# A change to a kernel

A Trainium2 kernel in Tile. Each change is traced through the code before it is run; then its result is given, and at the end why.

## The inputs

From the reference program:

~~~python
D_MODEL = 1024
BATCH = 1
SEQ = 512
DEPTH = 1
GLA_HEADS = 4
GLA_DK = D_MODEL // 8
GLA_DV = D_MODEL // 4
GLA_RANK = 16
GLA_TAU = 16.0
GLA_CHUNK = 64
SWA_HEADS = 16
SWA_KV_HEADS = 2
SWA_HEAD_DIM = 64
SWA_WINDOW = 128
ROPE_DIM = SWA_HEAD_DIM // 4
ROPE_THETA = 500000.0
D_FF = -((-8 * D_MODEL) // (3 * 256)) * 256
GLA_QK = GLA_HEADS * GLA_DK
GLA_V = GLA_HEADS * GLA_DV
SWA_Q = SWA_HEADS * SWA_HEAD_DIM
SWA_KV = SWA_KV_HEADS * SWA_HEAD_DIM
SPLIT_SIZES = (GLA_QK, GLA_QK, GLA_V, GLA_V, GLA_RANK, SWA_Q, SWA_KV, SWA_KV, D_MODEL, D_MODEL)
D_IN = sum(SPLIT_SIZES)
SPLIT_POINTS = tuple(int(s) for s in np.cumsum(SPLIT_SIZES)[:-1])
DEEPNORM_ALPHA = (2.0 * DEPTH) ** 0.25
DEEPNORM_BETA = (8.0 * DEPTH) ** -0.25
LN_EPS = 1e-5
RMS_EPS = 1e-6
kernel_name = 'hybrid_gla_swa_sink_gated_deepnorm'
_drawn_inputs = setup_inputs
def setup_inputs(seed: int = 0) -> dict:
    key = jax.random.key(seed)
    ks = jax.random.split(key, 18)
    f32 = jnp.float32
    L = DEPTH
    def nrm(k, shape, fan_in, scale=1.0):
        return jax.random.normal(k, shape, f32) * (scale * fan_in ** -0.5)
    def gain(k, shape):
        return 1.0 + 0.02 * jax.random.normal(k, shape, f32)
    def bias(k, shape, s=0.02):
        return s * jax.random.normal(k, shape, f32)
    x = jax.random.normal(ks[0], (BATCH, SEQ, D_MODEL), f32)
    offset = jax.random.randint(ks[1], (BATCH, 1), 0, 1024, dtype=jnp.int32)
    positions = offset + jnp.arange(SEQ, dtype=jnp.int32)[None, :]
    return {
        'x': x,
        'positions': positions,
        'w_in': nrm(ks[2], (L, D_MODEL, D_IN), D_MODEL),
        'w_decay_up': nrm(ks[3], (L, GLA_RANK, GLA_QK), GLA_RANK),
        'b_decay': bias(ks[4], (L, GLA_QK), 0.1),
        'gla_norm_g': gain(ks[5], (L, GLA_DV)),
        'w_branch_a': nrm(ks[6], (L, GLA_V, D_MODEL), GLA_V),
        'w_branch_b': nrm(ks[7], (L, SWA_Q, D_MODEL), SWA_Q),
        'sinks': 0.5 * jax.random.normal(ks[8], (L, SWA_HEADS), f32),
        'w_out': nrm(ks[9], (L, D_MODEL, D_MODEL), D_MODEL, DEEPNORM_BETA),
        'ln1_g': gain(ks[10], (L, D_MODEL)),
        'ln1_b': bias(ks[11], (L, D_MODEL)),
        'w_ffn_gate': nrm(ks[12], (L, D_MODEL, D_FF), D_MODEL),
        'w_ffn_up': nrm(ks[13], (L, D_MODEL, D_FF), D_MODEL),
        'w_ffn_down': nrm(ks[14], (L, D_FF, D_MODEL), D_FF, DEEPNORM_BETA),
        'ln2_g': gain(ks[15], (L, D_MODEL)),
        'ln2_b': bias(ks[16], (L, D_MODEL)),
    }
def setup_inputs(seed=0):
    import zlib
    import numpy as np
    out = dict(_drawn_inputs(seed))
    spreads = {}
    factors = {'w_decay_up': 3.239,
     'b_decay': 7.814,
     'gla_norm_g': 22.529,
     'sinks': 200.0,
     'ln1_g': 2.799,
     'ln1_b': 2.708,
     'ln2_g': 23.417,
     'ln2_b': 23.384,
     'w_branch_b': 3.981}
    for name, (base, spread) in spreads.items():
        noise = np.random.default_rng([zlib.crc32(name.encode()), seed]).standard_normal(out[name].shape)
        drawn = base * np.exp(spread * noise) if base else spread * noise
        out[name] = __import__('jax').numpy.asarray(drawn.astype(out[name].dtype))
    for name, factor in factors.items():
        out[name] = (out[name] * factor).astype(out[name].dtype)
    return out
~~~

## The kernel

This version passes the check below. Parts that the changes do not touch are left out, as marked.

~~~python
import math
from contextlib import ExitStack, nullcontext
import concourse.bass as bass
import concourse.tile as tile
from concourse import mybir
from concourse.masks import make_identity
from concourse._compat import with_exitstack
F32 = mybir.dt.float32
F32R = mybir.dt.float32r
I32 = mybir.dt.int32
AF = mybir.ActivationFunctionType
ALU = mybir.AluOpType
AX = mybir.AxisListType
P = 128
T = 512
D = 1024
NK = D // P
NT = T // P
FF = 2816
NF = FF // P
RANK = 16
DK = 128
DV = 256
HD = 64
ALPHA = 2.0 ** 0.25
LN_EPS = 1e-5
RMS_EPS = 1e-6
TAU = 16.0
NEG = -3.0e38
C_QA, C_KA, C_VA, C_RA, C_DL = 0, 512, 1024, 2048, 3072
C_QB, C_KB, C_GA, C_GB = 3088, 4112, 4368, 5392
@with_exitstack
def tile_decoder_layer(
    ctx: ExitStack,
    tc: tile.TileContext,
    x: bass.AP,
    positions: bass.AP,
    w_in: bass.AP,
    w_decay_up: bass.AP,
    b_decay: bass.AP,
    gla_norm_g: bass.AP,
    w_branch_a: bass.AP,
    w_branch_b: bass.AP,
    sinks: bass.AP,
    w_out: bass.AP,
    ln1_g: bass.AP,
    ln1_b: bass.AP,
    w_ffn_gate: bass.AP,
    w_ffn_up: bass.AP,
    w_ffn_down: bass.AP,
    ln2_g: bass.AP,
    ln2_b: bass.AP,
    rope: bass.AP,
    out: bass.AP,
):
# ... lines 56 to 70 stand in the diff
        return psum.tile([P, 512], F32, tag="mm", name=name)
    def ps_at(name):
        return psum.tile([P, 512], F32, tag="at", name=name)
    xv, ov = x[0], out[0]
    wi = w_in[0]
    def cols(w, c0, n=256):
        v = w.rearrange("(k p) c -> p k c", p=P)
        return [v[:, k : k + 1024 // n, c0 : c0 + n] for k in range(0, NK, 1024 // n)]
    def rows(w, k0, nk, c0):
        v = w.rearrange("(k p) c -> p k c", p=P)
        return [v[:, k : k + 2, c0 : c0 + 512] for k in range(k0, k0 + nk, 2)]
    units = []
    index = {}
    def plan(key, srcs):
        index[key] = (len(units), len(srcs), srcs[0].shape[2])
        for s in srcs:
            units.append((key, s))
    plan("kv", cols(wi, C_KB))
    for j in range(2):
        plan(("qb", j), cols(wi, C_QB + 256 * j))
    plan(("va", 0), rows(wi, 0, NK, C_VA))
    for j in range(2, 4):
        plan(("qb", j), cols(wi, C_QB + 256 * j))
    plan(("va", 1), rows(wi, 0, NK, C_VA + 512))
    for j in range(2):
        plan(("ka", j), cols(wi, C_KA + 256 * j))
    for j in range(2):
        plan(("qa", j), cols(wi, C_QA + 256 * j))
    for j in range(4):
        plan(("r", j), cols(wi, C_RA + 256 * j))
    for j in range(4):
        plan(("gb", j), cols(wi, C_GB + 256 * j))
    for j in range(4):
        plan(("bb", j), cols(w_branch_b[0], 256 * j))
    for j in range(4):
        plan(("ga", j), cols(wi, C_GA + 256 * j))
    for j in range(4):
        plan(("ba", j), cols(w_branch_a[0], 256 * j))
    for j in range(2):
        plan(("wo", j), rows(w_out[0], 0, NK, 512 * j))
# ... lines 111 to 118 stand in the diff
    def fetch_to(n):
# ... lines 120 to 126 stand in the diff
        while len(ready) < min(n, len(units)):
            i = len(ready)
# ... lines 129 to 139 stand in the diff
            ready.append([p[0:2] for p in parts])
            fetch_to(i + NRAW)
    def weight(key, k, c0, n):
        first, cnt, width = index[key]
        per = 1024 // width
        i = first + k // per
        prep_to(i + 1 + ahead[0])
        c0 += (k % per) * width
        size = 1024 // len(ready[i])
        wh, wl = ready[i][c0 // size]
        return wh[:, c0 % size : c0 % size + n], wl[:, c0 % size : c0 % size + n]
    ident = const.tile([P, P], F32, tag="ident", name="ident")
    make_identity(nc, ident)
    wd = [hold(f"wd{i}", F32R) for i in range(2)]
    for i in range(2):
        POOL.memset(wd[i].bitcast(F32), 0.0)
    mask = const.tile([P, 2, P], F32, tag="mask", name="mask")
    POOL.memset(mask, 0.0)
    POOL.affine_select(out=mask[:, 0, :], in_=mask[:, 0, :], compare_op=ALU.is_gt, fill=NEG,
                       base=0, pattern=[[1, P]], channel_multiplier=-1)
    POOL.affine_select(out=mask[:, 1, :], in_=mask[:, 1, :], compare_op=ALU.is_ge, fill=NEG,
                       base=0, pattern=[[-1, P]], channel_multiplier=1)
    ones = hold("ones")
    POOL.memset(ones, 1.0)
    POOL.memset(ones.rearrange("p (c t) -> p c t", t=P)[:, :, 0:1], 0.0)
    eps = const.tile([P, 1], F32, tag="eps", name="eps")
    POOL.memset(eps, LN_EPS)
    bdec = const.tile([P, 4], F32, tag="bdec", name="bdec")
# ... lines 168 to 174 stand in the diff
        return a, d
    def transpose_in(src, t, dh, dl, tag):
        ts = slice(t * P, (t + 1) * P)
        for kg in range(2):
            pt = ps_at(f"pt_{tag}{t}_{kg}")
            for kk in range(4):
                PE.transpose(pt[:, kk * P : (kk + 1) * P], src[kg][:, kk * P : (kk + 1) * P], ident)
            ks_ = slice(4 * kg, 4 * kg + 4)
            done = split_evac(pt.rearrange("p (k t) -> p k t", t=P), dh[:, ks_, ts], dl[:, ks_, ts])
        return done
    def load_x(t):
        xr = [scratch(f"x{t}_{i}") for i in range(2)]
        for i in range(2):
            nc.sync.dma_start(xr[i], xv[t * P : (t + 1) * P, i * 512 : (i + 1) * 512])
        return xr
    def feat_tile(ps, key, m, dh, dl, n0=0, n1=T, low_last=False):
        steps = []
        for k in range(NK):
            h, l = weight(key, k, m * P, P)
            steps += [(0, k, h, dh), (0, k, h, dl), (1, k, l, dh)]
        if low_last:
            steps.sort(key=lambda s: s[0])
        for i, (_, k, w, d) in enumerate(steps):
            PE.matmul(ps[:, n0:n1], w, d[k][:, n0:n1] if isinstance(d, list) else d[:, k, n0:n1],
                      start=i == 0, stop=i == 3 * NK - 1)
    nc.scalar.preload_act_table(AF.Sin)
    xr = [load_x(0), load_x(1)]
    fetch_to(2)
    xr += [load_x(2), load_x(3)]
    wraw = scratch("wlow").rearrange("p (k c) -> p k c", k=16)
    nc.sync.dma_start(wraw[:, 0:NK, 0:16], wi[:, C_DL : C_DL + RANK].rearrange("(k p) c -> p k c", p=P))
    fetch_to(3)
    nc.sync.dma_start(ropec, rope)
    posi = scratch("posi", I32)
    nc.sync.dma_start(posi, positions.broadcast_to([P, T]))
    ur = scratch("upraw")
    for i in range(6):
        nc.gpsimd.dma_start(ur[16 * i : 16 * i + 16], w_decay_up[0])
    nc.gpsimd.dma_start(bdec, b_decay[0].rearrange("(h p) -> p h", p=P))
    nc.gpsimd.dma_start(sink, sinks.broadcast_to([P, 16]))
    nc.gpsimd.dma_start(gng, gla_norm_g[0].rearrange("(h p) -> p h", p=P))
    pk, pv, pd = ps_mm("pk"), ps_mm("pv"), ps_mm("pd")
    def low_rank_in(n0, n1):
        for k in range(NK):
            w = wd[k // 4][:, (k % 4) * P : (k % 4 + 1) * P]
            PE.matmul(pd[:, n0:n1], w, xh[:, k, n0:n1], start=k == 0, stop=False)
            PE.matmul(pd[:, n0:n1], w, xl[:, k, n0:n1], start=False, stop=k == NK - 1)
    ahead[0] = 0
    transpose_in(xr[0], 0, xh, xl, "x")
    transpose_in(xr[1], 1, xh, xl, "x")
    prep_to(2)
    feat_tile(pk, "kv", 0, xh, xl, 0, 256, low_last=True)
    feat_tile(pv, "kv", 1, xh, xl, 0, 256, low_last=True)
    for i in range(2):
        w = wd[i].rearrange("p (k c) -> p k c", k=4)
        wr = wraw[:, 4 * i : 4 * i + 4, 0:16]
        ACT.copy(w[:, :, 0:16], wr)
        DVE.tensor_tensor(w[:, :, 16:32], wr, w[:, :, 0:16].bitcast(F32), ALU.subtract)
    transpose_in(xr[2], 2, xh, xl, "x")
    act_last, dve_last = transpose_in(xr[3], 3, xh, xl, "x")
    low_rank_in(0, 256)
    feat_tile(pk, "kv", 0, xh, xl, 256, T)
    ahead[0] = 3
    with tc.issue_after(act_last.ins), tc.issue_after(dve_last.ins):
        prep_to(5)
    feat_tile(pv, "kv", 1, xh, xl, 256, T)
    low_rank_in(256, T)
    rcos, rsin = hold("rcos"), hold("rsin")
    ang, turns = scratch("ang"), scratch("turns")
    magic = 1.5 * 2.0 ** 23
    c1, c2 = 6.25, 0.03125
    c3 = math.floor((2 * math.pi - c1 - c2) * 2 ** 17) / 2 ** 17
    c4 = 2 * math.pi - c1 - c2 - c3
    PI = 3.1415925
    with tc.issue_after(dve_last.ins):
        DVE.tensor_copy(ang, posi)
        DVE.tensor_scalar(ang, ang, ropec[:, 0:1], None, ALU.mult)
        DVE.tensor_scalar(turns, ang, 1.0 / (2 * math.pi), magic, ALU.mult, ALU.add)
        DVE.tensor_scalar(turns, turns, -magic, None, ALU.add)
        for c in (c1, c2, c3, c4):
            DVE.scalar_tensor_tensor(ang, turns, -c, ang, ALU.mult, ALU.add)
        DVE.tensor_scalar(rsin, ang, PI, -PI, ALU.min, ALU.max)
        ACT.activation(rsin, rsin, AF.Sin)
        DVE.tensor_scalar(rsin, rsin, ropec[:, 1:2], None, ALU.mult)
        DVE.tensor_scalar(turns, ang, math.pi / 2, -2 * math.pi, ALU.is_gt, ALU.mult)
        DVE.scalar_tensor_tensor(rcos, ang, math.pi / 2, turns, ALU.add, ALU.add)
# ... lines 261 to 263 left out
    def rotate(ps, name, scale):
        qs = scratch(f"{name}s")
        ACT.mul(qs, ps, scale)
        sh = scratch(f"{name}h")
        DVE.stream_shuffle(sh, qs, swap)
        POOL.tensor_tensor(qs, qs, rcos, ALU.mult)
        POOL.tensor_tensor(sh, sh, rsin, ALU.mult)
        DVE.tensor_tensor(qs, qs, sh, ALU.add)
        return qs
    LO, HI = slice(0, HD), slice(HD, P)
    kph = [hold(f"kph{i}", F32R) for i in range(2)]
    kpl = [hold(f"kpl{i}", F32R) for i in range(2)]
    vtok = hold("vtok")
    kr = rotate(pk, "kr", 1.0)
    for kv, own, oth in ((0, LO, HI), (1, HI, LO)):
        ACT.copy(kph[kv][own], kr[own])
        ACT.copy(kph[kv][oth], kr[own])
        DVE.tensor_tensor(kpl[kv][own], kr[own], kph[kv][own].bitcast(F32), ALU.subtract)
        DVE.tensor_tensor(kpl[kv][oth], kr[own], kph[kv][own].bitcast(F32), ALU.subtract)
    vf = scratch("vf")
    ACT.copy(vf, pv)
    def transpose_v():
        pvt = ps_at("pvt")
        for b in range(NT):
            PE.transpose(pvt[:, b * P : (b + 1) * P], vf[:, b * P : (b + 1) * P], ident)
        ACT.copy(vtok, pvt)
    qp = []
    def swa_query(j, m):
        pq = ps_mm(f"pq{j}_{m}")
        feat_tile(pq, ("qb", j), m, xh, xl)
        qr = rotate(pq, f"qr{j}_{m}", 0.125)
        for own, oth in ((LO, HI), (HI, LO)):
            t = hold(f"qp{len(qp)}", F32R)
            ACT.copy(t[own], qr[own])
            DVE.tensor_tensor(t[oth], qr[own], t[own].bitcast(F32), ALU.subtract)
            qp.append(t)
    obh, obl = [], []
    def swa_scores(g, b):
# ... lines 302 to 304 left out
        k0 = (b + 1 - nb) * P
        if b == 0:
            for a in range(2):
                obh.append(hold(f"obh{2 * g + a}", F32R))
                obl.append(hold(f"obl{2 * g + a}", F32R))
        mk = mask.rearrange("p a k -> p (a k)")[:, (2 - nb) * P :]
        hp = 4 // nb
        mx = stat(f"mx{g}_{b}", 4)
        sk = sink[:, 4 * g : 4 * g + 4]
        S = []
        for h0 in range(0, 4, hp):
            pt = ps_at(f"sc{g}_{b}_{h0}").rearrange("p (h k) -> p h k", h=hp)
            st = scratch(f"S{g}_{b}_{h0}").rearrange("p (h k) -> p h k", h=hp)
            for h in range(hp):
                q = qp[4 * g + h0 + h][:, b * P : (b + 1) * P]
                PE.matmul(pt[:, h, :], q, kph[kv][:, k0 : k0 + nk], start=True, stop=False)
                PE.matmul(pt[:, h, :], q, kpl[kv][:, k0 : k0 + nk], start=False, stop=True)
            for h in range(hp):
                S.append(st[:, h, :])
                DVE.tensor_tensor_reduce(st[:, h, :], pt[:, h, :], mk, 1.0, sk[:, h0 + h : h0 + h + 1],
                                         ALU.add, ALU.max, mx[:, h0 + h : h0 + h + 1])
        nm = stat(f"nm{g}_{b}", 4)
        DVE.tensor_scalar(nm, mx, -1.0, None, ALU.mult)
        es = stat(f"es{g}_{b}", 4)
        DVE.tensor_tensor(es, sk, mx, ALU.subtract)
        den = stat(f"den{g}_{b}", 4)
# ... lines 331 to 333 left out
        DVE.tensor_tensor(den, den, es, ALU.add)
        DVE.reciprocal(den, den)
        for h in range(4):
            DVE.tensor_scalar(S[h], S[h], den[:, h : h + 1], None, ALU.mult)
        return S, nb
    def swa_values(g, b, S, nb):
        kv = g // 2
        PT = []
        for n in range(nb):
            pt = ps_at(f"pp{g}_{b}_{n}")
            for h in range(4):
                PE.transpose(pt[:, h * P : (h + 1) * P], S[h][:, n * P : (n + 1) * P], ident)
            d = scratch(f"PT{g}_{b}_{n}")
            if n == 0:
                ACT.copy(d, pt)
            else:
                DVE.tensor_copy(d, pt)
            PT.append(d.rearrange("p (h q) -> p h q", h=4))
        po = ps_at(f"po{g}_{b}").rearrange("p (a q) -> p a q", q=P)
        for n in range(nb):
            for par in range(2):
                blk = b + 1 - nb + n
                PE.matmul(po[par * HD : (par + 1) * HD, 0:2, :],
                          vtok[:, blk * P + kv * HD : blk * P + (kv + 1) * HD],
                          PT[n][:, par::2, :], start=n == 0, stop=n == nb - 1)
        bs = slice(b * P, (b + 1) * P)
        for a in range(2):
            split_evac(po[:, a, :], obh[2 * g + a][:, bs], obl[2 * g + a][:, bs])
    va = [[None] * 2 for c in range(NT)]
    def gla_values(j):
        for c in range(NT):
            va[c][j] = hold(f"va{c}_{j}")
        pa = [ps_mm(f"pva{j}_{c}") for c in range(NT)]
        for k in range(NK):
            h, l = weight(("va", j), k, 0, 512)
            for c in range(NT):
                cs = slice(c * P, (c + 1) * P)
                for i, (d, w) in enumerate(((xh, h), (xl, h), (xh, l))):
                    PE.matmul(pa[c], d[:, k, cs], w, start=k == 0 and i == 0, stop=k == NK - 1 and i == 2)
            if k == NK - 1:
                for c in range(NT):
                    ACT.copy(va[c][j], pa[c])
            if k % 2:
                yield
    def low_rank():
        ds_ = hold("dstack", F32R)
        ACT.copy(ds_[0:32], pd[0:32])
        ACT.copy(ds_[64:96], pd[0:32])
        DVE.tensor_tensor(ds_[32:64], pd[0:32], ds_[0:32].bitcast(F32), ALU.subtract)
        us = hold("upstack", F32R)
        ACT.copy(us[0:96], ur[0:96])
        DVE.tensor_tensor(us[64:96], ur[64:96], us[64:96].bitcast(F32), ALU.subtract)
        return ds_, us
    ks, qs, fdec, kt = [None] * 4, [None] * 4, [None] * 4, [None] * 4
    def decay(h, ds_, us):
        pz = ps_at(f"pz{h}")
        PE.matmul(pz, us[0:96, h * P : (h + 1) * P], ds_[0:96], start=True, stop=True)
        bd = bdec[:, h : h + 1]
        e, zm = scratch(f"e{h}"), scratch(f"zm{h}")
        ACT.activation(e, pz, AF.Abs, bias=bd)
        DVE.tensor_scalar(zm, pz, bd, 0.0, ALU.add, ALU.min)
        ACT.activation(e, e, AF.Exp, scale=-1.0)
        ACT.activation(e, e, AF.Ln, bias=1.0)
        POOL.tensor_tensor(zm, zm, e, ALU.subtract)
        DVE.tensor_tensor_scan(e, ones, zm, 0.0, ALU.mult, ALU.add)
        ev = e.rearrange("p (c t) -> p c t", t=P)
        mid, last = ev[:, :, 63:64], ev[:, :, 127:128]
        f = stat(f"f{h}", 4)
        DVE.tensor_tensor(f.unsqueeze(2), last, mid, ALU.subtract)
        DVE.tensor_tensor(f[:, 0:3].unsqueeze(2), f[:, 0:3].unsqueeze(2), mid[:, 1:4], ALU.add)
# ... lines 404 to 406 left out
        POOL.tensor_tensor(zm.rearrange("p (c t) -> p c t", t=P), ev, mid.broadcast_to([P, 4, P]), ALU.subtract)
        ks[h], qs[h] = hold(f"ks{h}"), hold(f"qs{h}")
        ACT.activation(ks[h], zm, AF.Exp, scale=-1.0 / TAU)
        ACT.activation(qs[h], zm, AF.Exp, scale=1.0 / TAU)
    def gla_key(h):
        ps = ps_mm(f"pka{h}")
        feat_tile(ps, ("ka", h // 2), h % 2, xh, xl)
        DVE.tensor_tensor(ks[h], ps, ks[h], ALU.mult)
    def gla_query(h):
        ps = ps_mm(f"pqa{h}")
        feat_tile(ps, ("qa", h // 2), h % 2, xh, xl)
        DVE.scalar_tensor_tensor(qs[h], ps, DK ** -0.5, qs[h], ALU.mult, ALU.mult)
    oah, oal = [None] * NK, [None] * NK
    rs = [None] * NK
    sc, orow = [None] * 4, [None] * 4
    ss = const.tile([P, 4, NT], F32, tag="ss", name="ss")
    def silu_r(i):
        ps = ps_mm(f"pr{i}")
        feat_tile(ps, ("r", i // 2), i % 2, xh, xl)
        rs[i] = hold(f"rs{i}")
        ACT.activation(rs[i], ps, AF.Sigmoid)
        DVE.tensor_tensor(rs[i], ps, rs[i], ALU.mult)
    def refine(y, v, w):
        DVE.reciprocal(y, y)
        if y.shape[1] == 1:
            DVE.tensor_scalar(w, v, y, y, ALU.mult, ALU.mult)
        else:
            DVE.tensor_tensor(w, y, y, ALU.mult)
            DVE.tensor_tensor(w, w, v, ALU.mult)
        DVE.tensor_scalar(w, w, -0.5, 1.5, ALU.mult, ALU.add)
        return DVE.tensor_tensor(y, y, w, ALU.mult)
    St = [[None] * NT for h in range(4)]
    vs = [None] * 4
    def pair(name, new=scratch):
        return new(f"{name}h", F32R), new(f"{name}l", F32R)
    def split(src, name):
        h, l = pair(name)
        split_evac(src, h, l)
        return h, l
    def product(out_, lhs, rhs, start, stop):
        for n, (i, j) in enumerate(((0, 0), (1, 0), (0, 1))):
            PE.matmul(out_, lhs[i], rhs[j], start=start and n == 0, stop=stop and n == 2)
    def part(hl, c, n):
        return [t[:, c * n : (c + 1) * n] for t in hl]
    def value(h, c):
        return part(vs[h][c // 2], c % 2, DV)
    def gla_pairs(h):
        pt = ps_at(f"gs{h}")
        for c in range(NT):
            cs = slice(c * P, (c + 1) * P)
            PE.matmul(pt[:, cs], ks[h][:, cs], qs[h][:, cs], start=True, stop=True)
        raw_ = hold(f"gsc{h}")
        ACT.copy(raw_, pt)
        rv = raw_.rearrange("p (c t) -> p c t", t=P)
        POOL.affine_select(out=rv, in_=rv, compare_op=ALU.is_ge, fill=0.0, base=0,
                           pattern=[[0, NT], [1, P]], channel_multiplier=-1)
        pk_ = ps_at(f"pkt{h}")
        for c in range(NT):
            PE.transpose(pk_[:, c * P : (c + 1) * P], ks[h][:, c * P : (c + 1) * P], ident)
        kt[h] = split(pk_, f"kt{h}")
        vs[h] = [pair(f"v{h}_{i}", hold) for i in range(2)]
        for c in range(NT):
            src = va[c][h // 2][:, (h % 2) * DV : (h % 2 + 1) * DV]
            vh, vl = value(h, c)
            ACT.copy(vh, src)
            POOL.tensor_tensor(vl, src, vh.bitcast(F32), ALU.subtract)
        qs[h] = split(qs[h], f"qs{h}")
        sc[h] = split(raw_, f"sc{h}")
    def gla_states(h):
        last = None
        pk_ = [ps_at(f"gk{h}_{i}") for i in range(2)]
# ... lines 478 to 484 stand in the diff
            else:
# ... lines 486 to 492 stand in the diff
        for i in range(2):
            po = ps_at(f"go{h}_{i}")
            for cc in range(2):
                c = 2 * i + cc
                o = po[:, cc * DV : (cc + 1) * DV]
                product(o, part(sc[h], c, P), value(h, c), True, c == 0)
                if c:
# ... lines 500 to 506 stand in the diff
    def gla_norm():
        v = stat("vrms", 16)
        DVE.tensor_scalar(v, ss.rearrange("p h c -> p (h c)"), 1.0 / DV, RMS_EPS, ALU.mult, ALU.add)
        y, w = stat("yrms", 16), stat("wrms", 16)
        ACT.activation(y, v, AF.Sqrt)
        refine(y, v, w)
        return y
    def gla_out(h, y):
        for c in range(NT):
            oc = orow[h][c // 2][:, (c % 2) * DV : (c % 2 + 1) * DV]
            DVE.tensor_scalar(oc, oc, y[:, 4 * h + c : 4 * h + c + 1], None, ALU.mult)
        for d in range(2):
            i = 2 * h + d
            pt = ps_at(f"pot{h}_{d}")
            for c in range(NT):
                oc = orow[h][c // 2][:, (c % 2) * DV + d * P : (c % 2) * DV + (d + 1) * P]
                PE.transpose(pt[:, c * P : (c + 1) * P], oc, ident)
            DVE.scalar_tensor_tensor(rs[i], pt, gng[:, d : d + 1], rs[i], ALU.mult, ALU.mult)
            oah[i], oal[i] = hold(f"oah{i}", F32R), hold(f"oal{i}", F32R)
            ACT.copy(oah[i], rs[i])
            POOL.tensor_tensor(oal[i], rs[i], oah[i].bitcast(F32), ALU.subtract)
    gate = []
    def gate_b(i):
        ps = ps_mm(f"pgb{i}")
        feat_tile(ps, ("gb", i // 2), i % 2, xh, xl)
        t = hold(f"gb{i}")
        ACT.activation(t, ps, AF.Sigmoid)
        gate.append(t)
    LAG = 2
    todo = [(g, b) for g in range(4) for b in range(NT)]
    pend = []
    def swa_step():
        if todo:
            u = todo.pop(0)
            pend.append((*u, *swa_scores(*u)))
        if len(pend) > LAG or (pend and not todo):
            swa_values(*pend.pop(0))
    swa_query(0, 0)
    transpose_v()
    swa_query(0, 1)
    ds_, us = low_rank()
    tc.keep_in_program_order(nc.scalar.preload_act_table_set("natural_log_exp_and_others"))
    for m in range(2):
        swa_query(1, m)
        swa_step()
    for _ in gla_values(0):
# ... lines 553 to 556 left out
            swa_step()
    for _ in gla_values(1):
        swa_step()
    decay(0, ds_, us)
    for h in range(4):
        gla_key(h)
        if h < 3:
            decay(h + 1, ds_, us)
        swa_step()
    fill = [lambda h=h: gla_query(h) for h in range(4)] + [lambda i=i: silu_r(i) for i in range(8)]
    while todo or pend:
        fill.pop(0)()
        swa_step()
    def pairs(h):
        while len(fill) > 11 - h:
            fill.pop(0)()
        gla_pairs(h)
    pairs(0)
    fill.pop(0)()
    gla_states(0)
    for h in range(4):
        if h < 3:
            pairs(h + 1)
        fill.pop(0)()
        gla_rows(h)
        if h < 3:
            fill.pop(0)()
            gla_states(h + 1)
    for step in fill:
        step()
    y = gla_norm()
    for i in range(8):
        gate_b(i)
        if i % 2:
            gla_out(i // 2, y)
    for j in range(4):
        for m in range(2):
            ps = ps_mm(f"pbb{j}_{m}")
            feat_tile(ps, ("bb", j), m, obh, obl)
            DVE.tensor_tensor(gate[2 * j + m], ps, gate[2 * j + m], ALU.mult)
    gate_a = []
    for j in range(4):
        for m in range(2):
            ps = ps_mm(f"pga{j}_{m}")
            feat_tile(ps, ("ga", j), m, xh, xl)
# ... lines 602 to 607 stand in the diff
            i = 2 * j + m
            ps = ps_mm(f"pba{j}_{m}")
# ... lines 610 to 633 stand in the diff
        DVE.bn_aggr(mv, stats)
        y, v, w = stat(f"y{name}{t}", 1), stat(f"v{name}{t}", 1), stat(f"w{name}{t}", 1)
        ACT.activation(y, mv[:, 1:2], AF.Sqrt, bias=eps)
        DVE.tensor_scalar(v, mv[:, 1:2], LN_EPS, None, ALU.add)
        def centre(i):
            r = res[t][i]
            DVE.scalar_tensor_tensor(r, r, mv[:, 0:1], g[i], ALU.subtract, ALU.mult)
        centre(0)
        if not urgent:
            centre(1)
        scaled = refine(y, v, w)
        if urgent:
            centre(1)
        for i in range(2):
            c0 = aside[i]
            if c0 < 512:
                r = res[t][i][:, c0:]
                DVE.scalar_tensor_tensor(r, r, y, b[i][:, c0:], ALU.mult, ALU.add)
            if c0:
                r = res[t][i][:, :c0]
                ACT.mul(r, r, y)
                POOL.tensor_tensor(r, r, b[i][:, :c0], ALU.add)
        return scaled
    def new_stats(name):
        return [const.tile([P, 3, 6], F32, tag=f"bn{name}{t}", name=f"bn{name}{t}") for t in range(NT)]
    st1 = new_stats("a")
    pw = [ps_mm(f"pw{t}") for t in range(NT)]
    for k in range(NK):
        h, l = weight(("wo", 0), k, 0, 512)
        for t in range(NT):
            ts = slice(t * P, (t + 1) * P)
            for i, (d, w) in enumerate(((mh, h), (ml, h), (mh, l))):
                PE.matmul(pw[t], d[k][:, ts], w, start=k == 0 and i == 0, stop=k == NK - 1 and i == 2)
# ... lines 667 to 673 stand in the diff
        n = 0
        for k in range(NK):
            for d, w in ((mh, wo[k][0]), (ml, wo[k][0]), (mh, wo[k][1])):
                PE.matmul(ps, d[k][:, ts], w, start=n == 0, stop=n == 3 * NK - 1)
                n += 1
# ... lines 679 to 696 stand in the diff
            feat_tile(ps, (key, 0), m, h1h, h1l, n0, n1)
    for m in range(2):
        swiglu(m, first[m][2], first[2 + m][2])
    for f in range(2, NF):
        pg, pu = ps_mm(f"pg{f}"), ps_mm(f"pu{f}")
# ... lines 702 to 741 stand in the diff
    import numpy as np
    c = np.zeros((P, 2), np.float32)
    for p in range(P):
        d = p % HD
        if d < 16:
            c[p, 0] = np.float32(500000.0 ** (-(d % 8) / 8.0))
            c[p, 1] = -1.0 if d < 8 else 1.0
    return c
def kernel(**inputs):
    import numpy as np
    import concourse.bacc as bacc
    from concourse.bass_utils import run_bass_kernel_spmd
    nc = bacc.Bacc("TRN2", target_bir_lowering=False, num_devices=1)
    arrays, args = {}, []
    feed = [(n, np.ascontiguousarray(inputs[n])) for n in _INS] + [("rope", rope_constants())]
    for name, a in feed:
        arrays[f"in_{name}_dram"] = a
        args.append(nc.dram_tensor(f"in_{name}_dram", a.shape, mybir.dt.from_np(a.dtype), kind="ExternalInput").ap())
    args.append(nc.dram_tensor("out_0_dram", (1, T, D), F32, kind="ExternalOutput").ap())
    with tile.TileContext(nc, schedule_with_timeline_sim=True) as tc:
        tile_decoder_layer(tc, *args)
    r = run_bass_kernel_spmd(nc, [arrays], core_ids=[0])
    return r.results[0]["out_0_dram"]
~~~

## The check

Each version is built for the chip and then run in the instruction-level simulator with its race detector on. The run must end, and the outputs must be finite and agree with the reference within bounds. A version can fail by a data race, a semaphore race, a deadlock, NaN or inf, wrong values, a read of memory that it has not written, or a refusal by the build. The simulator fills memory that was never written with NaN and refuses most reads of bytes that still belong to an earlier tile. Tile gives a tile its slot at its first write; tiles of one tag take their slots in the order in which the code first writes them, while other ready work may be reordered; a deadlock over slots is found when the kernel is built.

## Change 1, to the kernel above

~~~diff
--- before.py
+++ after.py
@@ -56,15 +56,18 @@
     nc = tc.nc
     PE, ACT, DVE, POOL = nc.tensor, nc.scalar, nc.vector, nc.gpsimd
     const = ctx.enter_context(tc.tile_pool(name="const", bufs=1))
-    pool = ctx.enter_context(tc.tile_pool(name="pool", bufs=1))
     small = ctx.enter_context(tc.tile_pool(name="small", bufs=6))
+    wpool = ctx.enter_context(tc.tile_pool(name="weights", bufs=1))
     psum = ctx.enter_context(tc.tile_pool(name="psum", bufs=4, space=bass.MemoryType.PSUM))
-    def big(name):
-        return pool.tile([P, NK, T], F32R, tag="big", name=name, bufs=2)
+    def phase(name, side="left"):
+        return tc.alloc_tile_pool(name=name, bufs=1, side=side, reuse_waits="tile")
+    right = phase("xparts", "right")
+    early = phase("early")
+    mix = phase("mix")
     def hold(name, dt=F32):
-        return pool.tile([P, 512], dt, tag="hold", name=name, bufs=44)
+        return mix.tile([P, 512], dt, tag="hold", name=name, bufs=44)
     def scratch(name, dt=F32):
-        return pool.tile([P, 512], dt, tag="scratch", name=name, bufs=12)
+        return early.tile([P, 512], dt, tag="scratch", name=name, bufs=12)
     def stat(name, n):
         return small.tile([P, n], F32, tag=f"st{n}", name=name)
     def ps_mm(name):
@@ -111,8 +114,6 @@
     for j in range(NF // 2):
         plan(("fg", j), cols(w_ffn_gate[0], 256 * j))
         plan(("fu", j), cols(w_ffn_up[0], 256 * j))
-    for j in range(2):
-        plan(("dn", j), rows(w_ffn_down[0], 0, NF, 512 * j))
     ahead = [3]
     NRAW = 3
     raws, ready = [], []
@@ -120,7 +121,7 @@
         while len(raws) < min(n, len(units)):
             i = len(raws)
             src = units[i][1]
-            raw = pool.tile([P, 1024], F32, tag="raw", name=f"raw{i}", bufs=NRAW)
+            raw = wpool.tile([P, 1024], F32, tag="raw", name=f"raw{i}", bufs=NRAW)
             nc.sync.dma_start(raw.rearrange("p (a b) -> p a b", b=src.shape[2]), src)
             raws.append(raw)
     def prep_to(n):
@@ -129,11 +130,10 @@
             fetch_to(i + 1)
             raw = raws[i]
             if units[i][0] == ("wo", 1):
-                parts = [(hold(f"wh{i}_{n}", F32R), hold(f"wl{i}_{n}", F32R), raw[:, 512 * n : 512 * n + 512])
-                         for n in range(2)]
+                parts = [(four(f"wh{i}", F32R), four(f"wl{i}", F32R), raw)]
             else:
-                parts = [(pool.tile([P, 1024], F32R, tag="wh", name=f"wh{i}", bufs=5),
-                          pool.tile([P, 1024], F32R, tag="wl", name=f"wl{i}", bufs=5), raw)]
+                parts = [(wpool.tile([P, 1024], F32R, tag="wh", name=f"wh{i}", bufs=5),
+                          wpool.tile([P, 1024], F32R, tag="wl", name=f"wl{i}", bufs=5), raw)]
             for wh, wl, src in parts:
                 ACT.copy(wh, src)
                 DVE.tensor_tensor(wl, src, wh.bitcast(F32), ALU.subtract)
@@ -168,7 +168,7 @@
     gng = const.tile([P, 2], F32, tag="gng", name="gng")
     sink = const.tile([P, 16], F32, tag="sink", name="sink")
     ropec = const.tile([P, 2], F32, tag="ropec", name="ropec")
-    xh, xl = big("xh"), big("xl")
+    xh, xl = [right.tile([P, NK, T], F32R, tag=n, name=n) for n in ("xh", "xl")]
     def split_evac(src, dh, dl):
         a = ACT.copy(dh, src)
         d = DVE.tensor_tensor(dl, src, dh.bitcast(F32), ALU.subtract)
@@ -478,7 +478,7 @@
         for c in range(NT - 1):
             p = pk_[c // 2][:, (c % 2) * DV : (c % 2 + 1) * DV]
             product(p, part(kt[h], c, P), value(h, c), True, True)
-            S2 = pool.tile([P, DV], F32, tag="state", name=f"state{h}_{c}", bufs=2)
+            S2 = early.tile([P, DV], F32, tag="state", name=f"state{h}_{c}", bufs=2)
             f = fdec[h][:, c : c + 1]
             if c == 0:
                 DVE.tensor_scalar(S2, p, f, None, ALU.mult)
@@ -486,7 +486,7 @@
                 DVE.tensor_tensor(S2, p, last, ALU.add)
                 DVE.tensor_scalar(S2, S2, f, None, ALU.mult)
             last = S2
-            St[h][c + 1] = [pool.tile([P, DV], F32R, tag="state2", name=f"state{h}_{c}_{i}", bufs=6) for i in range(2)]
+            St[h][c + 1] = [early.tile([P, DV], F32R, tag="state2", name=f"state{h}_{c}_{i}", bufs=6) for i in range(2)]
             split_evac(S2, *St[h][c + 1])
     def gla_rows(h):
         orow[h] = [hold(f"or{h}_{i}") for i in range(2)]
@@ -500,7 +500,7 @@
                     product(o, part(qs[h], c, P), St[h][c], False, True)
             DVE.tensor_copy(orow[h][i], po)
             for cc in range(2):
-                sq = pool.tile([P, DV], F32, tag="state", name=f"sq{h}_{i}_{cc}", bufs=2)
+                sq = early.tile([P, DV], F32, tag="state", name=f"sq{h}_{i}_{cc}", bufs=2)
                 o = orow[h][i][:, cc * DV : (cc + 1) * DV]
                 DVE.tensor_tensor_reduce(sq, o, o, 1.0, 0.0, ALU.mult, ALU.add,
                                          ss[:, h, 2 * i + cc : 2 * i + cc + 1])
@@ -602,6 +602,8 @@
             t = hold(f"ga{j}_{m}")
             ACT.activation(t, ps, AF.Sigmoid)
             gate_a.append(t)
+    right.release()
+    right = phase("merged", "right")
     mh, ml = [], []
     for j in range(4):
         for m in range(2):
@@ -610,24 +612,38 @@
             feat_tile(ps, ("ba", j), m, oah, oal)
             DVE.tensor_tensor(gate_a[i], ps, gate_a[i], ALU.mult)
             DVE.tensor_tensor(gate[i], gate[i], gate_a[i], ALU.add)
-            th, tl = hold(f"mh{i}", F32R), hold(f"ml{i}", F32R)
+            th, tl = [right.tile([P, T], F32R, tag=f"{n}{i}", name=f"{n}{i}") for n in ("mh", "ml")]
             ACT.copy(th, gate[i])
             POOL.tensor_tensor(tl, gate[i], th.bitcast(F32), ALU.subtract)
             mh.append(th)
             ml.append(tl)
+    mix.release()
+    early.release()
+    late = phase("late")
+    def two(name, tag, bufs, dt=F32):
+        return late.tile([P, 512], dt, tag=tag, name=name, bufs=bufs)
+    def scratch(name, dt=F32):
+        return two(name, "scratch", 4, dt)
     def vec_bcast(v, name):
-        ts = [hold(f"{name}{i}") for i in range(2)]
+        ts = [two(f"{name}{i}", "gain", 4) for i in range(2)]
         for i in range(2):
             nc.gpsimd.dma_start(ts[i], v[:, i * 512 : (i + 1) * 512].broadcast_to([P, 512]))
         return ts
-    res = [[hold(f"res{t}_{i}") for i in range(2)] for t in range(NT)]
+    res = [[two(f"res{t}_{i}", "res", 8) for i in range(2)] for t in range(NT)]
     for t in range(NT):
         for i in range(2):
             nc.gpsimd.dma_start(res[t][i], xv[t * P : (t + 1) * P, i * 512 : (i + 1) * 512])
     g1, b1 = vec_bcast(ln1_g, "g1"), vec_bcast(ln1_b, "b1")
-    def norm_part(ps, t, i, stats, slot, c0=0, c1=512):
+    def four(name, dt=F32):
+        return late.tile([P, 1024], dt, tag="four", name=name, bufs=12)
+    top = phase("h1")
+    h1h, h1l = [top.tile([P, NK, T], F32R, tag=n, name=n) for n in ("h1h", "h1l")]
+    def norm_part(ps, t, i, stats, slot, c0=0, c1=512, first=True):
         r = res[t][i][:, c0:c1]
-        DVE.scalar_tensor_tensor(r, r, ALPHA, ps[:, c0:c1], ALU.mult, ALU.add)
+        if first:
+            DVE.scalar_tensor_tensor(r, r, ALPHA, ps[:, c0:c1], ALU.mult, ALU.add)
+        else:
+            DVE.tensor_tensor(r, r, ps[:, c0:c1], ALU.add)
         DVE.bn_stats(stats[:, slot, :], r)
     def norm_end(t, stats, g, b, name, aside=(0, 0), urgent=False):
         mv = stat(f"mv{name}{t}", 2)
@@ -667,7 +683,6 @@
     for t in range(NT):
         norm_part(pw[t], t, 0, st1[t], 0)
     wo = [weight(("wo", 1), k, 0, 512) for k in range(NK)]
-    h1h, h1l = big("h1h"), big("h1l")
     for t in range(NT):
         ps = ps_mm(f"pw1_{t}")
         ts = slice(t * P, (t + 1) * P)
@@ -679,18 +694,15 @@
         norm_part(ps, t, 1, st1[t], 1)
         norm_end(t, st1[t][:, 0:2, :], g1, b1, "a")
         transpose_in(res[t], t, h1h, h1l, "h")
-    ah, al = [], []
+    HF = NF // 2
+    NP_ = (HF + 1) // 2
+    act = [[four(f"act{h}_{p}").rearrange("p (k t) -> p k t", k=2) for p in range(NP_)] for h in range(2)]
     def swiglu(f, pg, pu):
+        a = act[f // HF][f % HF // 2][:, f % HF % 2, :]
         sg = scratch(f"sg{f}")
         ACT.activation(sg, pg, AF.Sigmoid)
         DVE.tensor_tensor(sg, pg, sg, ALU.mult)
-        DVE.tensor_tensor(sg, pu, sg, ALU.mult)
-        new = hold if f < 18 else scratch
-        th, tl = new(f"ah{f}", F32R), new(f"al{f}", F32R)
-        ACT.copy(th, sg)
-        POOL.tensor_tensor(tl, sg, th.bitcast(F32), ALU.subtract)
-        ah.append(th)
-        al.append(tl)
+        DVE.tensor_tensor(a, pu, sg, ALU.mult)
     first = [(m, key, ps_mm(f"p{key}{m}")) for key in ("fg", "fu") for m in range(2)]
     for n0, n1 in ((0, 256), (256, T)):
         for m, key, ps in first:
@@ -702,40 +714,165 @@
         feat_tile(pg, ("fg", f // 2), f % 2, h1h, h1l)
         feat_tile(pu, ("fu", f // 2), f % 2, h1h, h1l)
         swiglu(f, pg, pu)
+    right.release()
+    right = phase("operands", "right")
+    top.release()
+    top = phase("sums")
+    ssum = [top.tile([P, 2, 256], F32, tag=f"ssum{p}", name=f"ssum{p}") for p in range(NP_)]
     g2, b2 = vec_bcast(ln2_g, "g2"), vec_bcast(ln2_b, "b2")
     st2 = new_stats("b")
-    def down(k, t, ps, w, start, stop, c0=0, c1=512):
-        ts = slice(t * P, (t + 1) * P)
-        h, l = w
-        for n, (d, w) in enumerate(((ah, h), (al, h), (ah, l))):
-            PE.matmul(ps[:, c0:c1], d[k][:, ts], w[:, c0:c1], start=start and n == 0, stop=stop and n == 2)
-    pw = [ps_mm(f"pdn0_{t}") for t in range(NT)]
-    for k in range(NF):
-        w = weight(("dn", 0), k, 0, 512)
-        for t in range(NT):
-            down(k, t, pw[t], w, k == 0, k == NF - 1)
-    for t in range(NT):
-        norm_part(pw[t], t, 0, st2[t], 0)
-    spans = [[(0, 512)]] * (NT - 1) + [[(0, 256), (256, 512)]]
-    pw = [[(ps_mm if len(c) == 1 else ps_at)(f"pdn1_{t}_{i}") for i in range(len(c))] for t, c in enumerate(spans)]
-    split = NF - 8
-    for k in range(split):
-        w = weight(("dn", 1), k, 0, 512)
-        for t in range(NT):
-            for ps, span in zip(pw[t], spans[t]):
-                down(k, t, ps, w, k == 0, False, *span)
-    last = [weight(("dn", 1), k, 0, 512) for k in range(split, NF)]
-    aside = [(0, 0), (0, 0), (512, 512), (256, 0)]
-    scaled = None
-    for t in range(NT):
-        for n, (ps, span) in enumerate(zip(pw[t], spans[t])):
-            for k in range(split, NF):
-                down(k, t, ps, last[k - split], False, k == NF - 1, *span)
-            with tc.issue_after(scaled.ins) if n else nullcontext():
-                norm_part(ps, t, 1, st2[t], 1 + n, *span)
-        scaled = norm_end(t, st2[t][:, 0 : 1 + len(spans[t]), :], g2, b2, "b", aside[t], t == NT - 1)
+    wd_rows = w_ffn_down[0].rearrange("(k p) c -> p k c", p=P)
+    LOH, HIH = slice(0, 256), slice(256, 512)
+    def n_of(p):
+        return min(2, HF - 2 * p)
+    def quarter(h, c, p):
+        k0 = HF * h + 2 * p
+        return wd_rows[:, k0 : k0 + n_of(p), 512 * c : 512 * c + 512]
+    def load(name, p, src):
+        home, bufs = (wpool, NRAW) if name in ("b11", "b21") else (top, 7)
+        raw = home.tile([P, 1024], F32, tag="raw", name=f"raw{name}{p}", bufs=bufs)
+        nc.sync.dma_start(raw.rearrange("p (k c) -> p k c", c=512)[:, : n_of(p)], src)
+        return raw
+    def add(raw, p, src):
+        nc.gpsimd.dma_start(raw.rearrange("p (k c) -> p k c", c=512)[:, : n_of(p)], src, accum_op=ALU.add)
+    def split_w(name, p, raw):
+        n = 512 * n_of(p)
+        wh, wl = [wpool.tile([P, 1024], F32R, tag=t, name=f"{t}{name}{p}", bufs=5) for t in ("wh", "wl")]
+        ACT.copy(wh[:, :n], raw[:, :n])
+        DVE.tensor_tensor(wl[:, :n], raw[:, :n], wh[:, :n].bitcast(F32), ALU.subtract)
+        return wh, wl
+    def split_a(name, p, src):
+        op = right.tile([P, 2, 2, 256], F32R, tag="op", name=f"op{name}{p}", bufs=8)
+        n = n_of(p)
+        ACT.copy(op[:, 0, :n], src[:, :n])
+        POOL.tensor_tensor(op[:, 1, :n], src[:, :n], op[:, 0, :n].bitcast(F32), ALU.subtract)
+        return op
+    def combine(dst, p, in0, in1, op):
+        n = n_of(p)
+        DVE.tensor_tensor(dst[:, :n], in0[:, :n], in1[:, :n], op)
+    def quad(h, half, p):
+        return act[h][p][:, :, half]
+    def terms(ps, op, w, p, t, start, stop, c0=0, c1=512):
+        todo = [(j, x, y) for j in range(n_of(p)) for x, y in ((0, 0), (1, 0), (0, 1))]
+        for i, (j, x, y) in enumerate(todo):
+            PE.matmul(ps[:, c0:c1], op[:, x, j, t * P : (t + 1) * P], w[y][:, 512 * j + c0 : 512 * j + c1],
+                      start=start and i == 0, stop=stop and i == len(todo) - 1, skip_group_check=True)
+    def both(ps, op, w, p, start, stop):
+        for t in range(2):
+            terms(ps[t], op, w, p, t, start, stop)
+    def op_a11(p):
+        return split_a("a11", p, quad(0, LOH, p))
+    def op_s1(p):
+        combine(ssum[p], p, quad(0, HIH, p), quad(1, HIH, p), ALU.subtract)
+        return split_a("s1", p, ssum[p])
+    def op_s2(p):
+        combine(ssum[p], p, ssum[p], quad(0, LOH, p), ALU.subtract)
+        return split_a("s2", p, ssum[p])
+    def op_a22(p):
+        return split_a("a22", p, quad(1, HIH, p))
+    def op_a12(p):
+        return split_a("a12", p, quad(1, LOH, p))
+    def op_s3(p):
+        s3 = scratch(f"s3{p}").rearrange("p (k t) -> p k t", k=2)
+        combine(s3, p, quad(0, LOH, p), quad(0, HIH, p), ALU.subtract)
+        return split_a("s3", p, s3)
+    def op_s4(p):
+        combine(ssum[p], p, quad(1, LOH, p), ssum[p], ALU.add)
+        return split_a("s4", p, ssum[p])
+    X, Y = [[ps_mm(f"dn{n}{t}") for t in range(2)] for n in "xy"]
+    W, Z = [[ps_at(f"dn{n}{t}") for t in range(2)] for n in "wz"]
+    last = NP_ - 1
+    b11 = [load("b11", p, quarter(0, 0, p)) for p in range(3)]
+    traw = {}
+    for p in range(NP_):
+        if p >= NP_ - 3:
+            q = p - (NP_ - 3)
+            traw[q] = load("t", q, quarter(0, 0, q))
+            if q >= 1:
+                add(traw[q - 1], q - 1, quarter(0, 1, q - 1))
+        if p + 3 < NP_:
+            b11.append(load("b11", p + 3, quarter(0, 0, p + 3)))
+        both(X, op_a11(p), split_w("b11", p, b11[p]), p, p == 0, p == last)
+    for t in range(2):
+        r = res[t][0]
+        DVE.scalar_tensor_tensor(r, r, ALPHA, X[t], ALU.mult, ALU.add)
+    b21, t3 = {}, {}
+    for s in range(NP_ + 2):
+        if s + 3 < NP_:
+            traw[s + 3] = load("t", s + 3, quarter(0, 0, s + 3))
+        if 2 <= s + 2 < NP_:
+            add(traw[s + 2], s + 2, quarter(0, 1, s + 2))
+        if s >= NP_ - 1:
+            q = s - (NP_ - 1)
+            b21[q] = load("b21", q, quarter(1, 0, q))
+        if s < NP_:
+            w1, o1 = split_w("t1", s, traw[s]), op_s1(s)
+            add(traw[s], s, quarter(1, 1, s))
+            both(Y, o1, w1, s, s == 0, s == last)
+        if 0 <= s - 1 < NP_:
+            p = s - 1
+            w2, o2 = split_w("t2", p, traw[p]), op_s2(p)
+            add(traw[p], p, quarter(1, 0, p))
+            both(X, o2, w2, p, False, p == last)
+        if 0 <= s - 2 < NP_:
+            p = s - 2
+            both(W, op_a22(p), split_w("t4", p, traw[p]), p, p == 0, p == last)
+    for t in range(2):
+        r = res[t][1]
+        DVE.scalar_tensor_tensor(r, r, ALPHA, X[t], ALU.mult, ALU.subtract)
+        for i, ps in ((0, W), (1, Y)):
+            r = res[2 + t][i]
+            DVE.scalar_tensor_tensor(r, r, ALPHA, ps[t], ALU.mult, ALU.add)
+    for p in range(NP_):
+        if p + 3 < NP_:
+            b21[p + 3] = load("b21", p + 3, quarter(1, 0, p + 3))
+        if p >= 1:
+            t3[p - 1] = load("t3", p - 1, quarter(0, 1, p - 1))
+        if p >= 2:
+            add(t3[p - 2], p - 2, quarter(1, 1, p - 2))
+        both(Z, op_a12(p), split_w("b21", p, b21[p]), p, p == 0, p == last)
+    for t in range(2):
+        norm_part(Z[t], t, 0, st2[t], 0, first=False)
+    b22 = {}
+    for p in range(NP_):
+        if p + 5 < NP_:
+            t3[p + 5] = load("t3", p + 5, quarter(0, 1, p + 5))
+        if p + 4 < NP_:
+            add(t3[p + 4], p + 4, quarter(1, 1, p + 4))
+        if p >= 2:
+            b22[p - 2] = load("b22", p - 2, quarter(1, 1, p - 2))
+        both(X, op_s3(p), split_w("t3", p, t3[p]), p, False, p == last)
+    for t in range(2):
+        r = res[2 + t][1]
+        DVE.tensor_tensor(r, r, X[t], ALU.subtract)
+        DVE.bn_stats(st2[2 + t][:, 1, :], r)
+        norm_part(X[t], 2 + t, 0, st2[2 + t], 0, first=False)
+    def store(t):
         nc.sync.dma_start(ov[t * P : (t + 1) * P, 0:512], res[t][0])
         nc.scalar.dma_start(ov[t * P : (t + 1) * P, 512:D], res[t][1])
+    for p in range(4, NP_):
+        b22[p] = load("b22", p, quarter(1, 1, p))
+    early_ = 2
+    for p in range(early_):
+        both(Y, op_s4(p), split_w("b22", p, b22[p]), p, False, False)
+    ops = [op_s4(p) for p in range(early_, NP_)]
+    ws = [split_w("b22", p, b22[p]) for p in range(early_, NP_)]
+    for t in range(2):
+        norm_end(2 + t, st2[2 + t][:, 0:2, :], g2, b2, "b", (512, 512))
+        store(2 + t)
+    scaled = None
+    for t in range(2):
+        spans = [(0, 512)] if t == 0 else [(0, 256), (256, 512)]
+        for n, (c0, c1) in enumerate(spans):
+            for p in range(early_, NP_):
+                terms(Y[t], ops[p - early_], ws[p - early_], p, t, False, p == last, c0, c1)
+            with tc.issue_after(scaled.ins) if n else nullcontext():
+                norm_part(Y[t], t, 1, st2[t], 1 + n, c0, c1, first=False)
+        scaled = norm_end(t, st2[t][:, 0 : 1 + len(spans), :], g2, b2, "b", (0, 0) if t == 0 else (256, 0), t == 1)
+        store(t)
+    right.release()
+    top.release()
+    late.release()
 _INS = ["x", "positions", "w_in", "w_decay_up", "b_decay", "gla_norm_g", "w_branch_a", "w_branch_b",
         "sinks", "w_out", "ln1_g", "ln1_b", "w_ffn_gate", "w_ffn_up", "w_ffn_down", "ln2_g", "ln2_b"]
 def rope_constants():
~~~

### Trace

1. The hunks, in diff order.
- Pool setup: one `pool` becomes `wpool`, right-side `xparts`, and left-side `early` and `mix`. `hold` (44 slots) lives in `mix`, `scratch` (12) in `early`.
- Plan: the `dn` units go. `raw`, `wh`, `wl` move to `wpool`. `("wo", 1)` parts use tag `four`.
- `xh`, `xl` go in `right`. `state`, `state2`, `sq` go in `early`.
- After gate_a: `right` is swapped to `merged` for mh/ml. `mix` and `early` are released, then `late` opens (scratch 4, gain 4, res 8, four 12). `top` holds h1h/h1l.
- `norm_part` gains `first`.
- swiglu writes unsplit F32 into `act` tiles.
- The down projection becomes a seven-product block scheme with accumulating DMAs, `ssum`, an `op` tag (8), a `raw` tag in `top` (7), and banks X, Y, W, Z.

2. Space, in bytes per partition. `wpool` is 3·4096 + 10·4096 = 53248. const is about 2560 and small about 960, using 32-byte padding. Phase one: right 32768, early 24576+2048+6144 = 32768, mix 90112; total 212416. The old kernel: 32768+90112+24576+12288+40960+8192+3520 = 212416, the same. Late with h1: 8192+8192+16384+49152 = 81920, plus 32768 and 32768, which is smaller. Last phase: late 81920, operands 8·4096 = 32768, sums 6·2048+7·4096 = 40960; 155648+56768 = 212416. Usable space is about 208 KiB (212992), so every phase fits, at the passing total or below.

3. Are the releases nested? Left: `early`, `mix`; then `mix.release()`, `early.release()`, `late`, `top`; then `top` is swapped, and the end is `top.release()`, `late.release()`. Right holds one pool at a time. Last-in-first-out holds.

4. Does anything use a released pool's tile? `xh` is last read by the `ga` loop, before `right.release()`. The oah/gate tiles are read in the `ba` loop, before `mix.release()`. `pair(name, new=scratch)` keeps the early scratch as its default, but only GLA calls it. `ident`, `eps` and the stats are const or small. Calls to `scratch` after the rebinding reach `late`. Closed in the printed lines. The few left-out lines are not judged.

5. Can `four` be called before it is defined? `cols` gives 2 units per key, `rows` gives 4 per `wo`. The last unit i of `("ba", 3)` runs `prep_to(i + 4)`, whose highest index is i+3, the third unit of `("wo", 0)`. The first `("wo", 1)` unit is i+5, reached only inside the `("wo", 0)` loop, after `def four`. With one part of 1024, `size` = 1024 and c0 = 0 or 512, correct.

6. Slots of `four`: 8 for wo, then 12 for act, on 12 slots. The first four act tiles are free at once. The rest wait for the `pw1` matmuls, which depend on no act tile. No cycle. Indices: f=0 → act[0][0] row 0; f=10 → act[0][5] row 0; f=11 → act[1][0] row 0; f=21 → act[1][5] row 0. Row 1 of each p=5 tile is never written.

7. Is that unwritten row read? `n_of(5)` = min(2, 11−10) = 1. `combine`, `split_a`, `split_w`, `load`, `add` and `terms` all cut by `n_of`. `quarter(1, c, 5)` starts at 21 and takes one row of 22. `split_w` reads 512 columns, exactly those loaded. Closed.

8. Algebra. A11=quad(0,LO), A21=quad(0,HI), A12=quad(1,LO), A22=quad(1,HI); B(h,c) is `quarter(h,c)`.
- X = A11B11, added to res[0..1][0].
- T1=B11+B12, S1=A21−A22, Y=S1T1.
- T2=T1+B22, S2=S1−A11; X becomes A21(B11+B12+B22) − A22(B11+B12+B22) − A11(B12+B22).
- T4=T2+B21, W=A22T4.
- res[t][1] takes −X, res[2+t][0] takes W, res[2+t][1] takes Y.
- Z=A12B21 completes C11.
- S3=A11−A21, T3=B12+B22; X becomes A21B11−A22(B11+B12+B22).
- W+X = A21B11+A22B21 = C21. Y−X = A21B12+A22B22 = C22.
- S4=A12+S2; Y gains S4·B22, and −X(old)+Y = A11B12+A12B22 = C12.
Each output gets ALPHA once; the later updates use `first=False`, tensor_tensor or the subtraction. All signs match.

9. Do the T buffers hold the right sum at each read? X loop p=3,4,5 loads traw 0,1,2 and adds B12 to 0 and 1. s=0: load 3, add B12 to 2. s=1: load 4, add to 3. s=2: load 5, add to 4. s=3: add to 5, used at s=5. Within s, `split_w("t1")` precedes `add(... quarter(1, 1, s))`; the next trip splits t2 and then adds B21; the one after splits t4. The Trainium skill's DMA page says accumulation must come from GpSimd, and that an accumulate beside another access of its bytes must wait for that DMA's semaphore. `add` is on gpsimd, and each pair touches the same tile, a dependency that Tile turns into a wait. T3: t3[4] gets B22 at p=0 and t3[5] at p=1, before trips 4 and 5.

10. `raw` in top, 7 slots: six traw, t3[0] seventh. t3[1] takes a slot freed by traw in the W passes, and t3[5] (twelfth) needs five freed. b22[0] at X trip 2 needs traw[5] freed, already read. b22[1], the fourteenth, needs t3[0], read at trip 0. b22[5], the eighteenth, needs t3[4], read at trip 4. In `wpool`, `load("b11", 3)` comes before the split of b11[0], with 3 slots: a cycle? The split needs only b11[0]'s own DMA and a `wh` and a `wl` slot. The sync DMA waits, ACT and DVE go on. b21[3] is alike. b21[0..2] are loaded after all b11 reads in code.

11. `wh`/`wl`, 5 slots: the tail holds four (`ws`), after two freed by the early products. `op`, 8 slots: the tail holds four. `gain`: g2/b2 wait for g1/b1's last reads, all of them in code before. No wait closes a cycle.

12. Banks: X and Y take four `mm`, W and Z four `at`, eight in all. Does resuming with `start=False` after a read keep the sum? The PSUM page says that VectorE leaves `has_written` alone, and that a matmul without `first_mm` adds where the bit is set; only X's first matmul has start, in its own bank. The final Y[1] reads columns 0..255 and then PE writes 256..511 of the same bank. The same-tile bank dependency orders them, costing time only. The earlier separate banks are not needed for correctness.

13. `ssum` in place: S1 is split before S2 overwrites it, and S4 follows the S2 splits. DVE ops take one PSUM input each. GpSimd ops touch SBUF only. Stats: st2[2+t] has slots 1 and 0 filled before `[:, 0:2]`; st2[0] has 0 and 1; st2[1] has 0, 1 and 2. `scaled` is set at t=0 before `n=1` uses it at t=1.

14. Precision: the operand sums are F32 and split high/low again after combining. One level of this scheme gives only a small growth of rounding.

15. Weighing: no fault found. The riskiest access is the repeated accumulation into `traw` between splits, closed by `add(traw[s], s, quarter(1, 1, s))` standing after `split_w("t1", s, traw[s])` on one tile. The remaining doubt is the region reuse across released pools and the exact space total. The forecast is a pass.

Verdict before the run: it passes the check (chance of passing: 86 in 100).

### Result

The version passed the check. It also gave the right result on a Trainium2 chip.

## Why change 1 passed

A near version was refused by the build:

~~~text
ValueError: Not enough space for pool "mix" with 88 kb per partition, max_allocated=0 in MemoryType.SB. There was 76.28125 kb per partition left
  Pool allocated at kernel.py:63
  line 892, in kernel: tile_decoder_layer(tc, *args)
~~~

From that version to this one (the hunks that bear on the fault; 10 others are left out):

~~~diff
--- before.py
+++ after.py
@@ -116,5 +116,5 @@
         plan(("fu", j), cols(w_ffn_up[0], 256 * j))
     ahead = [3]
-    NRAW = 6
+    NRAW = 3
     raws, ready = [], []
     def fetch_to(n):
~~~

The refused place is SBUF while `right`, `early` and `mix` are open together; by the printed lines the last phase (`late`, `operands` and `sums`) needs the same total. `mix` needs 44 × 2048 = 90112 bytes, which is the message's 88 kb. `NRAW = 3` keeps it within space, because `raw` sits in `wpool` with `bufs=NRAW` at 4096 bytes a slot.

The near version had `NRAW = 6`, three more slots, or 12288 bytes (12 kb). Its build found 76.28125 kb left for `mix`. Adding 12 kb gives 88.28125 kb, so the passing version clears this point by 0.28125 kb, or 288 bytes. One more slot of `raw` would not fit (not run). The rule is that pools open at the same time must fit together in one partition; it comes from the message.

The phases that open later reuse the space released by `mix.release()`, `early.release()` and `right.release()`.

The arithmetic has its own risk, in `traw`. Each buffer gets its first addition before any split; from then on it is split and only then extended, as with `split_w("t1", s, traw[s])` before `add(traw[s], s, quarter(1, 1, s))`. Both touch one tile, so Tile orders them. Expanding the seven products gives the four blocks of the down projection exactly. The near version never reached that part, so its run says nothing about it.

The trace in hindsight. Step 2 decided it: the space sum fits, and the near refusal confirms that the margin at `mix` is small; the step's own sum for the last phase is equal to it. Its "total 212416" leaves about 400 bytes below a limit of about 212,800, while the message implies 288. By that limit the total at `mix` is about 212,500; the printed lines do not show the other 100 or so bytes.

Step 12 is false in "only X's first matmul has start". Y, W and Z also start, each with its first product, so each of the eight banks has one starting matmul. The sums survive because each start comes first in its bank.

Recounting the slots in steps 6, 10 and 11 and the algebra in step 8 gives the same values. The pass settles the doubts over region reuse and step 14's precision guess for these inputs. Step 4 left the omitted lines unjudged.

To carry over. When one pool is divided into phases, add up in bytes all pools open together at each opening, including small constants, since a few extra slots in a long-lived pool can exceed the margin. For buffers updated in place by accumulating DMAs, check that each sum that a product uses is split before the next addition to the same tile.
